# A change to a kernel

A Trainium2 kernel in raw Bass. Each change is traced through the code before it is run; then its result is given, and at the end why.

## The inputs

From the reference program:

~~~python
D_MODEL = 1024
BATCH = 1
SEQ = 2048
DEPTH = 1
PLE_DIM = 256
HEAD_DIM = 64
N_ATTN_HEADS = 8
ATTN_WIDTH = N_ATTN_HEADS * HEAD_DIM
DILATED_BRANCHES = ((128, 1), (512, 4), (2048, 16))
ATTN_BLOCK = 128
N_REL_BUCKETS = 32
REL_MAX_DISTANCE = 2048
SGU_GROUPS = 4
SGU_GROUP_WIDTH = 64
SGU_WIDTH = SGU_GROUPS * SGU_GROUP_WIDTH
SGU_CHUNK = 128
SSM_GROUP_CH = 16
SSM_WIDTH = 256
SSM_GROUPS = SSM_WIDTH // SSM_GROUP_CH
SSM_STATE = 64
MIX_WIDTH = ATTN_WIDTH + SGU_WIDTH + SSM_WIDTH
IN_WIDTH = 3 * ATTN_WIDTH + 2 * SGU_WIDTH + SSM_WIDTH
D_FF = 2816
FFN_CONV = 3
EPS = 1e-6
NEG_INF = -1e30
kernel_name = "hybrid_dilated_sgu_s5_block"
~~~

The reference program's inputs, by name, type and shape:

~~~text
x: float32 [1, 2048, 1024]
p: float32 [1, 1, 2048, 256]
rel_bias: float32 [32, 8]
norm_attn_g: float32 [1, 1024]
w_in: float32 [1, 1024, 2304]
sgu_ln_g: float32 [1, 256]
sgu_ln_b: float32 [1, 256]
sgu_w: float32 [1, 4, 128, 128]
sgu_b: float32 [1, 4, 128]
ssm_a_re: float32 [1, 16, 64]
ssm_a_im: float32 [1, 16, 64]
ssm_log_dt: float32 [1, 16]
ssm_b_re: float32 [1, 16, 64, 16]
ssm_b_im: float32 [1, 16, 64, 16]
ssm_c_re: float32 [1, 16, 16, 64]
ssm_c_im: float32 [1, 16, 16, 64]
ssm_d: float32 [1, 256]
ssm_glu_w: float32 [1, 256, 256]
ssm_glu_b: float32 [1, 256]
branch_norm_g: float32 [1, 1024]
w_out: float32 [1, 1024, 1024]
norm_ffn_g: float32 [1, 1024]
ffn_w_up: float32 [1, 1024, 5632]
ffn_conv_w: float32 [1, 3, 5632]
ffn_conv_b: float32 [1, 5632]
ffn_w_down: float32 [1, 2816, 1024]
norm_ple_g: float32 [1, 1024]
ple_w_gate: float32 [1, 1024, 1024]
ple_w_proj: float32 [1, 256, 1024]
final_norm_g: float32 [1024]
~~~

## The kernel

This version passes the check below. Parts that the changes do not touch are left out, as marked.

~~~python
from contextlib import ExitStack
import numpy as np
import concourse.bass as bass
from concourse import mybir
F32 = mybir.dt.float32
F32R = mybir.dt.float32r
I32 = mybir.dt.int32
ALU = mybir.AluOpType
ACT = mybir.ActivationFunctionType
AX = mybir.AxisListType
P = 128
EPS = 1e-6
# ... lines 13 to 18 stand in the diff
    def __enter__(self):
        return self
    def __exit__(self, *a):
        self.stack.__exit__(*a)
# ... lines 23 to 30 stand in the diff
        return [self.stack.enter_context(self.nc.psum_tensor(f"{self.name}_bank{i}", [P, BANK], F32)) for i in range(n)]
    def sem(self, name):
        self.semaphores.append(self.nc.alloc_semaphore(name=f"{self.name}_{name}"))
        return self.semaphores[-1]
    def sems(self, name, n):
        return [self.sem(f"{name}{i}") for i in range(n)]
# ... lines 37 to 39 left out
def chunk_loads(stage, name, tile, w):
    loaded = stage.sems(f"{name}_loaded", w.shape[0] // P)
    return [(tile[:, k, 0:w.shape[1]], w[k * P:(k + 1) * P, :], loaded[k]) for k in range(w.shape[0] // P)]
def normalise_and_transpose(nc, name, src, gain, hi, lo, ident, tokens, loads_ahead=()):
    D = src.shape[1]
    KC = D // P
    TILES = BANK // P
    GROUPS = min(4, tokens // BANK)
    steps = tokens // (GROUPS * BANK)
    with Stage(nc, name) as st:
        rows = st.sb("rows", [P, GROUPS, TILES, D])
        squares = st.sb("squares", [P, 2, D])
        mean_sq = st.sb("mean_sq", [P, GROUPS, TILES])
        rms = st.sb("rms", [P, GROUPS, TILES])
        rstd = st.sb("rstd", [P, GROUPS, TILES])
        g = st.sb("gain", [P, KC])
        bank = st.banks()
        tile_loaded = st.sems("tile_loaded", GROUPS * TILES)
        gain_loaded = st.sem("gain_loaded")
        mean_ready = st.sem("mean_ready")
# ... lines 60 to 64 left out
        hi_written = st.sem("hi_written")
        lo_written = st.sem("lo_written")
# ... lines 67 to 86 left out
            def root(i, s):
                for t in range(TILES):
                    done = s * TILES + t
                    act.wait_ge(tile_loaded[done], i * DMA + DMA)
                    act.wait_ge(mean_ready, i * (GROUPS * TILES) + (done - 1 if done >= 2 else 0))
                    nc.scalar.activation(squares[:, done % 2], rows[:, s, t], ACT.Square, scale=D ** -0.5,
                                         accum_out=mean_sq[:, s, t:t + 1]).then_inc(mean_ready, 1)
                act.wait_ge(mean_eps_ready, i * GROUPS + (s + 1))
                nc.scalar.activation(rms[:, s], mean_sq[:, s], ACT.Sqrt).then_inc(rms_ready, 1)
# ... lines 96 to 151 left out
BRANCHES = ((128, 1), (512, 4), (2048, 16))
HEAD = 64
ROW = HEAD + 2
# ... lines 155 to 179 left out
    chunk, residue = divmod(block, dil)
    return residue * (BRANCHES[2][0] // dil) + chunk * P
def attention(nc, qk_hi, qk_lo, v, bands, bands_stored, partial, ident):
    T = qk_hi.shape[2]
    PAIRS = qk_hi.shape[0] // 2
    NB = len(BRANCHES)
# ... lines 186 to 192 left out
    for _ in range(HEADS):
# ... lines 194 to 204 left out
        RING = 3
# ... lines 206 to 208 left out
        bank = st.banks()
# ... lines 210 to 213 left out
        vals_loaded, stored = st.sems("vals_loaded", NB), st.sems("stored", NB)
# ... lines 215 to 420 left out
    def __init__(self, engine, done, per_step=0, i=0, n=0):
        self.engine, self.done, self.base, self.n = engine, done, i * per_step, n
# ... lines 423 to 429 left out
STATE = 64
# ... lines 431 to 441 left out
        both = list(out.shape)
# ... lines 443 to 448 left out
    def __init__(self, nc, keep, p, ident):
        self.nc, self.p, self.ident = nc, p, ident
        self.Q = p["a_re"].shape[0] // 2
        self.C = keep.sb("C", [P, 2, self.Q, CH])
        self.powers = keep.sb("powers", [P, 2, self.Q, L + 1])
        self.b_factor = keep.sb("b_factor", [P, 2, self.Q])
    def allocate(self, st, bank):
        Q = self.Q
        self.bank = bank
# ... lines 458 to 521 left out
        for _ in range(HALVINGS):
# ... lines 523 to 538 left out
def project_in(nc, x, gain, w_in, qk_hi, qk_lo, z, rel_bias, bias_table, bias_lines, bands, bands_stored, parameters, ident):
    T, D = x.shape
    KC = D // P
    TILES = BANK // P
    G = T // BANK
    QK = qk_hi.shape[0] * P
    WIDE = 2 * P
    NH, NB = rel_bias.shape[1], len(BRANCHES)
# ... lines 547 to 559 left out
        rows = st.sb("rows", [P, TILES, D])
        squares = st.sb("squares", [P, 2, D])
        mean_sq, rms, rstd = (st.sb(n, [P, G, TILES]) for n in ("mean_sq", "rms", "rstd"))
        g_cols = st.sb("gain", [P, KC])
        w_raw = [st.sb(f"w{s}", [P, KC, WIDE]) for s in range(2)]
        w_hi = [st.sb(f"w_hi{s}", [P, KC, WIDE], F32R) for s in range(2)]
        w_lo = [st.sb(f"w_lo{s}", [P, KC, WIDE], F32R) for s in range(2)]
        RING = 4
# ... lines 568 to 572 left out
        bank = st.banks()
# ... lines 574 to 577 left out
        w_hi_ready, w_lo_ready = st.sem("w_hi_ready"), st.sem("w_lo_ready")
        mean_ready, eps_added, rms_ready, rstd_ready, rows_scaled = (
            st.sem(n) for n in ("mean_ready", "eps_added", "rms_ready", "rstd_ready", "rows_scaled"))
        transposed, hi_written, lo_written = st.sem("transposed"), st.sem("hi_written"), st.sem("lo_written")
        product_ready, copied = st.sem("product_ready"), st.sem("copied")
        result_hi_ready, result_lo_ready = st.sem("result_hi_ready"), st.sem("result_lo_ready")
        stored = st.sems("stored", RING)
# ... lines 585 to 650 left out
            def square(g, t):
                n = g * TILES + t
                act.wait_ge(x_loaded[t], (g + 1) * DMA)
                if n >= 2:
                    act.wait_ge(mean_ready, n - 1)
                nc.scalar.activation(squares[:, n % 2], rows[:, t], ACT.Square, scale=D ** -0.5,
                                     accum_out=mean_sq[:, g, t:t + 1]).then_inc(mean_ready, 1)
            def root(g):
                act.wait_ge(eps_added, g + 1)
                nc.scalar.activation(rms[:, g], mean_sq[:, g], ACT.Sqrt).then_inc(rms_ready, 1)
# ... lines 661 to 699 left out
            def scale_rows(g):
                dve.wait_ge(mean_ready, (g + 1) * TILES)
                nc.vector.tensor_scalar(mean_sq[:, g], mean_sq[:, g], EPS, None, ALU.add).then_inc(eps_added, 1)
                dve.wait_ge(rms_ready, g + 1)
                nc.vector.reciprocal(rstd[:, g], rms[:, g]).then_inc(rstd_ready, 1)
                dve.wait_ge(rstd_ready, g + 1)
                for t in range(TILES):
                    nc.vector.tensor_scalar(rows[:, t], rows[:, t], rstd[:, g, t:t + 1], None, ALU.mult).then_inc(rows_scaled, 1)
# ... lines 708 to 787 left out
def state_space(nc, u, p, parameters, mix, ident, loads_ahead):
    T, W = u.shape
    G = W // CH
# ... lines 791 to 794 left out
    with Stage(nc, "ssm") as st:
        C, powers, b_factor = parameters.C, parameters.powers, parameters.b_factor
        B = st.sb("B", [P, 2, Q, CH])
# ... lines 798 to 819 left out
        bank = st.banks()
        u_grouped = st.sem("u_grouped")
        params, u_loaded, toeplitz_copied, glu_loaded, stored = (st.sem(n) for n in ("params", "u_loaded", "toeplitz_copied", "glu_loaded", "stored"))
# ... lines 823 to 829 left out
        Y = U_rows
# ... lines 831 to 958 left out
        def _(dve):
# ... lines 960 to 1037 left out
            for n in range(HM * L // 2 + 2):
                if n < HM * L // 2:
# ... lines 1040 to 1046 stand in the diff
    SW = ssm_out.shape[1]
    GW = z.shape[1] // 2
    AW = D - SW - GW
    GROUPS = sgu["w"].shape[0]
    C = GW // GROUPS
# ... lines 1052 to 1054 left out
    RING = 4
# ... lines 1056 to 1058 left out
    z_tiles, ssm_tiles, x_tiles, h_tiles = (a.rearrange("(n p) d -> n p d", p=P) for a in (z, ssm_out, x, h))
    with Stage(nc, "mixed") as st:
        w_hi, w_lo = st.sb("w_hi", [P, KC, D], F32R), st.sb("w_lo", [P, KC, D], F32R)
        g = st.sb("gain", [P, KC])
        part = [st.sb(f"part{r}", [P, NB * heads // 2, PAIR]) for r in range(RING)]
        rows = [st.sb(f"rows{r}", [P, D]) for r in range(RING)]
# ... lines 1065 to 1067 left out
        squares = st.sb("squares", [P, D])
# ... lines 1069 to 1078 left out
        square = st.sb("square", [P, GROUPS, C])
# ... lines 1080 to 1083 left out
        bank = st.banks(2 * HALVES + HALVES + 2)
# ... lines 1085 to 1093 left out
        w_hi_ready, w_lo_ready = st.sem("w_hi_ready"), st.sem("w_lo_ready")
        loaded, stored = st.sems("loaded", RING), st.sems("stored", 2)
        drop_ready, weight_ready, chained, combined = (st.sem(n) for n in ("drop_ready", "weight_ready", "chained", "combined"))
        mean_ready, eps_added, rms_ready, rstd_ready, scaled = (
            st.sem(n) for n in ("mean_ready", "eps_added", "rms_ready", "rstd_ready", "scaled"))
# ... lines 1099 to 1108 left out
        def _(sp):
            def load_rows(i, j):
                at = bass.ds(i * RING + j, 1)
                sp.dma_start(part[j].rearrange("p (b g) d -> p b (g d)", b=NB), part_tiles[at].rearrange("a p b d -> (a p) b d")).then_inc(loaded[j], DMA)
                sp.dma_start(rows[j][:, AW + GW:D], ssm_tiles[at].rearrange("a p d -> (a p) d")).then_inc(loaded[j], DMA)
                sp.dma_start(resid[j][:, :], x_tiles[at].rearrange("a p d -> (a p) d")).then_inc(loaded[j], DMA)
# ... lines 1115 to 1128 left out
            sp.dma_start(ln_shift[:, :], sgu["ln_b"].unsqueeze(0).to_broadcast([P, GW])).then_inc(setup, DMA)
            sp.dma_start(shift_rows[:, :], sgu["b"].rearrange("g t -> t g"), allow_slow_non_contiguous=True).then_inc(setup, DMA)
            load_z(0, 1)
            load_rows(0, 0)
            load_rows(0, 1)
            load_z(0, 2)
            load_z(0, 3)
            for j in range(2, RING):
                load_rows(0, j)
            for j in range(RING, RING + 3):
                sp.wait_ge(gelu_ready, j - RING + 1)
                load_z(0, j)
# ... lines 1141 to 1148 stand in the diff
                    nc.scalar.activation(w_hi[:, k, :], w_raw[:, k, :], ACT.Identity, scale=g[:, k:k + 1]).then_inc(w_hi_ready, 1)
            def weigh(i, j):
                act.wait_ge(drop_ready, i * RING + (j + 1))
                act.wait_ge(combined, i * RING + j)
                nc.scalar.activation(weight[:, :, :], drop[:, :, :], ACT.Exp, scale=-1.0).then_inc(weight_ready, 1)
# ... lines 1154 to 1162 left out
            def root(i, j):
                act.wait_ge(combined, i * RING + (j + 1))
                act.wait_ge(gate_out, i * RING + (j + 1))
                act.wait_ge(mean_ready, i * (RING * NS) + j * NS)
                for n, (a, width) in enumerate(segments):
                    nc.scalar.activation(squares[:, a:a + width], rows[j % RING][:, a:a + width], ACT.Square, scale=width ** -0.5,
                                         accum_out=mean[:, n:n + 1]).then_inc(mean_ready, 1)
                act.wait_ge(eps_added, i * RING + (j + 1))
                act.wait_ge(rstd_ready, i * RING + j)
                nc.scalar.activation(rms[:, :], mean[:, :], ACT.Sqrt).then_inc(rms_ready, 1)
            def scale_rows(i, j):
                act.wait_ge(rstd_ready, i * RING + (j + 1))
                for n, (a, width) in enumerate(segments):
                    part_of_row = rows[j % RING][:, a:a + width]
                    nc.scalar.activation(part_of_row, part_of_row, ACT.Copy, scale=rstd[:, n:n + 1]).then_inc(scaled, 1)
# ... lines 1178 to 1182 left out
            def step(i, last):
                for j in range(RING):
                    if j + 2 < RING or not last:
                        weigh(i, j + 2)
                    if j + 3 < RING or not last:
                        gelu(i, j + 3)
                    if j + 2 < RING or not last:
                        root(i, j + 2)
                    if j + 3 < RING or not last:
                        deviation(i, j + 3)
                    if j + 1 < RING or not last:
# ... lines 1194 to 1199 stand in the diff
                gelu(0, j)
            split_weights(3, 6)
# ... lines 1202 to 1205 left out
            root(0, 0)
            scale_rows(0, 0)
# ... lines 1208 to 1385 left out
        def _(pool):
# ... lines 1387 to 1399 left out
            def step(i, last):
                for j in range(RING):
# ... lines 1402 to 1405 left out
                    pool.dma_start(h_tiles[bass.ds(i * RING + j, 1)].rearrange("a p d -> (a p) d"), result[j % 2][:, :]).then_inc(stored[j % 2], DMA)
# ... lines 1407 to 1410 left out
            for j in range(3):
                normalise_gate(0, j)
# ... lines 1413 to 1419 stand in the diff
    N_TAPS = conv_w.shape[0] + 1
    F = w_down.shape[0] // P
    HALVES = 2
    PART = T // HALVES
    TG = PART // BANK
    TILES = BANK // P
    NH = D // BANK
    PASSES = TG * NH
# ... lines 1428 to 1433 left out
    RING = 4
    RAW = 4
    SLOTS = 8
    SQUARE_AT, ROOT_AT = (10, 12, 14, 16), 18
    TURN_AT, FINISH_AT = (2, 6, 10, 14), (15, 17, 18, 20)
    FIRST = ((1, 2, 5, 3, 6, 7), (1, 5, 2, 3, 6, 7))
    LAST_SUMS = ((6, 7, 4), (7, 4, 6))
    SUM_OF = {5: 0, 6: 1, 3: 2, 7: 3}
    VALUE, GATE = 0, 1
    def products(h):
        yield from ((0, kind) for kind in FIRST[h])
# ... lines 1445 to 1450 left out
    LO_HALF, SUM_HALF = 4 * KH + 3, 3 * KH + 1
    LO_NEEDED = [{1: 2 * KH, 2: 2 * KH, 5: 4 * KH, 3: 4 * KH, **{kind: 4 * KH + n + 1 for n, kind in enumerate(last)}} for last in LAST_SUMS]
    up_cols = w_up.rearrange("(k p) n -> p k n", p=P)
    down_rows = w_down.rearrange("(f p) n -> p f n", p=P)
# ... lines 1455 to 1469 stand in the diff
        a_early = st.sb("a_early", [P, 4, BANK], F32R)
        sums = st.over("sums", [P, 4, BANK], F32, nc.sbuf_base - 4 * BANK * 4)
        a_late = st.sb("a_late", [P, 4, BANK], F32R)
        STRIPS = 4 * EDGE + 2 * TG * BANK
        plain = st.over("strips", [P, STRIPS], F32, nc.sbuf_base - 4 * BANK * 4)
        st.sb("strips_rest", [P, STRIPS - 4 * BANK])
        raw = [plain[:, s * 2 * EDGE:(s + 1) * 2 * EDGE].rearrange("p (n t) -> p n t", n=2) for s in range(2)]
        conv = plain[:, 4 * EDGE:].rearrange("p (n g t) -> p n g t", n=2, g=TG)
        late = st.sb("late", [P, TILES, BANK])
# ... lines 1479 to 1482 left out
        mean_sq, rms, rstd = (st.sb(n, [P, HALVES * TG, TILES]) for n in ("mean_sq", "rms", "rstd"))
        g_cols = st.sb("gain", [P, KC])
        a_hi = [tile[:, n] for tile in (a_early, a_late) for n in (0, 2)]
        a_lo = [tile[:, n] for tile in (a_early, a_late) for n in (1, 3)]
        bank = st.banks()
        gain_loaded, taps_loaded, taps_turned, taps_ready, edge_cleared = (
            st.sem(n) for n in ("gain_loaded", "taps_loaded", "taps_turned", "taps_ready", "edge_cleared"))
# ... lines 1490 to 1496 stand in the diff
            st.sem(n) for n in ("p1_kept", "p5_kept", "u2_kept", "value0_ready", "value1_ready", "gate1_ready"))
        gate0_ready, conv_started, conv_step, conv_ready, gelu_ready, act_ready = (
            st.sem(n) for n in ("gate0_ready", "conv_started", "conv_step", "conv_ready", "gelu_ready", "act_ready"))
        halo_read, halo_kept = st.sem("halo_read"), st.sem("halo_kept")
        act_stored = st.sems("act_stored", RING)
        a_loaded = st.sems("a_loaded", RAW)
        a_hi_ready, a_lo_ready, a_done, gathered, added = (st.sem(n) for n in ("a_hi_ready", "a_lo_ready", "a_done", "gathered", "added"))
        resid_loaded, stored = st.sem("resid_loaded"), st.sem("stored")
# ... lines 1505 to 1537 left out
        def feature(a):
            n, f = divmod(a, F)
            return n // PASSES, n % PASSES, f
# ... lines 1541 to 1551 stand in the diff
        def up_banks(h, f):
            return bank[4 * h + f % 2], bank[4 * h + 2], bank[4 * h + 3]
        def down_bank(h, p, t):
            return bank[4 * ((h + p + 1) % 2) + t]
        def weights(h, f, kind):
            block_of = w_raw[(h * UNITS + f) % 2].rearrange("p n (s k) c -> p n s (k c)", s=2)
            return {1: block_of[:, VALUE, 0], 2: block_of[:, VALUE, 1], 4: block_of[:, GATE, 1]}[kind]
        @block.sync
        def _(sp):
            def load_rows(h, grp):
                for t in range(TILES):
                    sp.dma_start(rows_of(h, grp, t), row_tiles[(h * TG + grp) * TILES + t]).then_inc(rows_loaded[grp][t], DMA)
            def load_w(W):
                h, u = divmod(W, UNITS)
                if u < F:
                    for n in range(2):
                        col = (n * F + u) * P
# ... lines 1569 to 1574 left out
            def load_w_after(W):
                h, u = divmod(W, UNITS)
                if W + 2 < HALVES * UNITS:
                    sp.wait_ge(w_lo_ready, operand_count(h, at[h][u, 4]) if u < F else unit_count(h, u - F))
                    load_w(W + 2)
            def load_a(a):
                h, p, f = feature(a)
                o = (h * F + f) * TG + p // NH
                if a >= h * PASSES * F + RAW:
                    sp.wait_ge(a_lo_ready, a - RAW + 1)
                else:
# ... lines 1586 to 1592 stand in the diff
                    for r in range(RING):
                        sp.wait_ge(act_stored[r], (h + 1) * F * TG // RING * DMA)
                elif n:
                    sp.wait_ge(stored, n * DMA)
# ... lines 1597 to 1604 stand in the diff
            load_w(1)
            for h in range(HALVES):
# ... lines 1607 to 1609 left out
                for a in range(first, first + RAW):
                    load_a(a)
                for p in range(PASSES):
                    if h + 1 < HALVES and p == 2:
                        sp.wait_ge(transposed, ((h + 1) * TG) * KH + KH)
                        load_rows(h + 1, 1)
                    for j, fs in enumerate(unit_features):
# ... lines 1617 to 1621 left out
                        if h + 1 < HALVES and p == 0 and j == 0:
                            sp.wait_ge(act_ready, (h + 1) * F * TG)
# ... lines 1624 to 1626 left out
                        if h + 1 == HALVES and p in (1, 2) and j != 2 and p * PER_PASS + j < 2 * PER_PASS + 4:
                            n = (p - 1) * (PER_PASS - 1) + j - (j > 2)
                            part, src, loaded = w_gate_loads[n]
                            if n == 0:
                                sp.wait_ge(product_done, HALVES * N)
                            sp.dma_start(part, src).then_inc(loaded, DMA)
        @block.scalar
# ... lines 1634 to 1640 stand in the diff
                                     accum_out=mean_sq[:, h * TG + grp, t:t + 1]).then_inc(mean_ready, 1)
# ... lines 1642 to 1653 stand in the diff
                act.wait_ge(transposed, (h * TG + 1) * KH + k + 1)
                nc.scalar.activation(exact[6][:, k], two[:, :], ACT.Identity, scale=g_cols[:, chunk:chunk + 1])
                nc.scalar.activation(x_hi[3][:, k], two[:, :], ACT.Identity, scale=g_cols[:, chunk:chunk + 1]).then_inc(hi_written, 1)
                act.wait_ge(x_summed, h * SUM_HALF + 3 * k + 1)
                nc.scalar.copy(x_hi[5][:, k], exact[5][:, k]).then_inc(hi_written, 1)
            def split_sums(h, n):
                kind = LAST_SUMS[h][n]
                act.wait_ge(x_summed, h * SUM_HALF + 3 * KH + (1 if kind == 4 else 0))
                if h and kind == 6:
                    act.wait_ge(a_lo_ready, last_of_half(h - 1))
                nc.scalar.copy(x_hi[kind], exact[kind][:, :, :]).then_inc(hi_written, 1)
            def split_operand(h, j):
                f, kind = order[h][j]
                if kind in SUM_OF:
                    act.wait_ge(w_summed, (h * F + f) * 4 + SUM_OF[kind] + 1)
                    src = sums[:, SUM_OF[kind]]
                else:
                    wait_raw(act, h * UNITS + f)
                    src = weights(h, f, kind)
                wait_slot_free(act, h, j)
                nc.scalar.copy(slot(h, j)[0], src).then_inc(w_hi_ready, 1)
            def split_unit(h, u):
                if u == DOWN_UNITS:
                    return
                W = h * UNITS + F + u
# ... lines 1679 to 1681 left out
                nc.scalar.copy(ring[:, first:first + n], w_raw[W % 2].rearrange("p n k c -> p (n k c)")[:, 0:n * BANK].rearrange("p (f c) -> p f c", c=BANK)
                               ).then_inc(w_hi_ready, 1)
            def split_a(a):
                h, p, f = feature(a)
                act.wait_ge(a_loaded[a % RAW], (a // RAW + 1) * DMA)
                if a >= h * PASSES * F + RING:
                    wait_feature_done(act, *divmod(a - RING, F))
                elif a % RING < 2:
# ... lines 1690 to 1696 stand in the diff
                dst, src, kept = {1: (raw[f % 2][:, VALUE, 2:2 + BANK], X, p1_kept), 5: (raw[f % 2][:, GATE, 2 + BANK:2 + PART], Z, p5_kept),
                                  6: (raw[f % 2][:, VALUE, 2 + BANK:2 + PART], X, u2_kept), 4: (raw[f % 2][:, GATE, 2:2 + BANK], X, gate0_ready)}[kind]
                act.wait_ge(product_done, h * N + at[h][f, kind] + 1)
                if kind == 1:
                    if n_f >= 2:
                        act.wait_ge(conv_ready, (n_f - 1) * 4)
                    if h:
                        act.wait_ge(halo_kept, F)
                        nc.scalar.copy(raw[f % 2][:, :, 0:2], halo[:, f]).then_inc(halo_read, 1)
                nc.scalar.copy(dst, src[:, :]).then_inc(kept, 1)
            def start_conv(h, f, c):
                n_f = h * F + f
                n, tg = CONVS[c]
                if n_f:
                    act.wait_ge(act_ready, (n_f - 1) * TG + tg + 1)
                if (n, tg) == (GATE, 0):
                    src = up_banks(h, f)[0][:, :]
                else:
                    act.wait_ge({0: value0_ready, 1: value1_ready, 3: gate1_ready}[c], n_f + 1)
                    src = raw[f % 2][:, n, 2 + tg * BANK:2 + (tg + 1) * BANK]
                if h and f == 0 and c == 0:
                    act.wait_ge(transposed, (h + 1) * TG * KH)
                nc.scalar.activation(conv[:, n, tg], src, ACT.Identity, scale=taps[:, 2, n * F + f:n * F + f + 1],
                                     bias=taps[:, 3, n * F + f:n * F + f + 1]).then_inc(conv_started, 1)
# ... lines 1721 to 1735 stand in the diff
                split_second_group(0, k)
            for j in range(2, 4):
# ... lines 1738 to 1743 left out
            for h in range(HALVES):
# ... lines 1745 to 1774 left out
                for p in range(PASSES):
                    for j, fs in enumerate(unit_features):
# ... lines 1777 to 1780 left out
                        for f in fs:
# ... lines 1782 to 1784 left out
                            if h + 1 < HALVES and p % 2 == 0 and f in SQUARE_AT:
                                square(h + 1, p // 2, SQUARE_AT.index(f))
# ... lines 1787 to 1793 stand in the diff
                                split_sums(h + 1, FINISH_AT.index(f) - 1)
        @block.vector
# ... lines 1796 to 1803 stand in the diff
                for t in range(TILES):
                    nc.vector.tensor_scalar(rows_of(h, grp, t), rows_of(h, grp, t), rstd[:, n, t:t + 1], None, ALU.mult).then_inc(rows_scaled, 1)
            def split_first_group(h, k):
                one, two = turn_banks(h, 0, k)
                for i, (src, chunk, kind) in enumerate(((one, k, 1), (two, KH + k, 2))):
                    dve.wait_ge(hi_written, h * LO_HALF + 2 * k + i + 1)
                    nc.vector.scalar_tensor_tensor(x_lo[kind][:, k], src[:, :], g_cols[:, chunk:chunk + 1],
                                                   x_hi[kind][:, k].bitcast(F32), ALU.mult, ALU.subtract).then_inc(lo_written, 1)
            def split_second_group(h, k):
                one, two = turn_banks(h, 1, k)
                scale_one, scale_two = g_cols[:, k:k + 1], g_cols[:, KH + k:KH + k + 1]
# ... lines 1815 to 1820 stand in the diff
                nc.vector.scalar_tensor_tensor(x_lo[3][:, k], two[:, :], scale_two, x_hi[3][:, k].bitcast(F32), ALU.mult, ALU.subtract).then_inc(lo_written, 1)
                dve.wait_ge(x_summed, summed + 1)
                nc.vector.tensor_tensor(b22, b22, t1, ALU.subtract).then_inc(x_summed, 1)
                dve.wait_ge(hi_written, h * LO_HALF + 2 * KH + 2 * k + 2)
                nc.vector.tensor_tensor(x_lo[5][:, k], t1, x_hi[5][:, k].bitcast(F32), ALU.subtract).then_inc(lo_written, 1)
            def sum_last(h):
                t4 = exact[4][:, :, :]
                dve.wait_ge(x_summed, h * SUM_HALF + 3 * KH)
                nc.vector.tensor_tensor(t4, t4, exact[6][:, :, :], ALU.subtract).then_inc(x_summed, 1)
# ... lines 1830 to 1833 left out
            def sum_weights(h, f, which):
                W = h * UNITS + f
# ... lines 1836 to 1854 left out
            def split_operand(h, j):
                f, kind = order[h][j]
                src = sums[:, SUM_OF[kind]] if kind in SUM_OF else weights(h, f, kind)
                hi, lo = slot(h, j)
                dve.wait_ge(w_hi_ready, operand_count(h, j))
                nc.vector.tensor_tensor(lo, src, hi.bitcast(F32), ALU.subtract).then_inc(w_lo_ready, 1)
            def split_unit(h, u):
                if u == DOWN_UNITS:
                    return
                W = h * UNITS + F + u
                n, first = len(unit_features[u % PER_PASS]), unit_region(h, u)
                dve.wait_ge(w_hi_ready, unit_count(h, u))
                nc.vector.tensor_tensor(ring[:, first + 4:first + 4 + n], w_raw[W % 2].rearrange("p n k c -> p (n k c)")[:, 0:n * BANK].rearrange("p (f c) -> p f c", c=BANK),
# ... lines 1868 to 1875 stand in the diff
                n, tg, src, kept, ready = {2: (VALUE, 0, Y, p1_kept, value0_ready), 3: (VALUE, 1, Z, u2_kept, value1_ready),
                                           7: (GATE, 1, X, p5_kept, gate1_ready)}[kind]
                dst = raw[f % 2][:, n, 2 + tg * BANK:2 + (tg + 1) * BANK]
                dve.wait_ge(product_done, h * N + at[h][f, kind] + 1)
                dve.wait_ge(kept, n_f + 1)
                nc.vector.tensor_tensor(dst, src[:, :], dst, ALU.add).then_inc(ready, 1)
# ... lines 1882 to 1898 left out
            def multiply(h, f, tg):
# ... lines 1900 to 1902 left out
                if h and o < h * F * TG + RING:
                    dve.wait_ge(stored, h * PASSES * DMA)
                dve.wait_ge(gelu_ready, o + 1)
                nc.vector.tensor_tensor(act_out[:, o % RING, :], conv[:, VALUE, tg], conv[:, GATE, tg], ALU.mult).then_inc(act_ready, 1)
            def add_resid(h, p):
                n = h * PASSES + p
                dve.wait_ge(resid_loaded, (n + 1) * DMA)
                for t in range(TILES):
# ... lines 1911 to 1922 stand in the diff
                split_operand(0, j)
            for k in range(KH):
# ... lines 1925 to 1939 left out
            for h in range(HALVES):
# ... lines 1941 to 1983 left out
                for p in range(PASSES):
                    for j, fs in enumerate(unit_features):
# ... lines 1986 to 1991 left out
                        for f in fs:
# ... lines 1993 to 2005 left out
                            if h + 1 < HALVES and p == 3 and f in FINISH_AT[1:]:
                                split_sums(h + 1, FINISH_AT.index(f) - 1)
            add_resid(HALVES - 1, PASSES - 1)
        @block.tensor
        def _(pe):
            def turn(h, grp, k):
# ... lines 2012 to 2023 stand in the diff
                for out, chunk in zip(turn_banks(h, grp, k), (k, KH + k)):
                    for t in range(TILES):
                        mm = pe.transpose(out[:, t * P:(t + 1) * P], rows_of(h, grp, t)[:, chunk * P:(chunk + 1) * P], ident[:, :])
                mm.then_inc(transposed, 1)
            def multiply(h, j):
                f, kind = order[h][j]
                n_f = h * F + f
                X, Y, Z = up_banks(h, f)
                out = {2: Y, 5: Z, 3: Z}.get(kind, X)
# ... lines 2033 to 2038 stand in the diff
                if kind == 1 and f >= 2:
# ... lines 2040 to 2071 left out
            def down(h, p):
                for j, fs in enumerate(unit_features):
# ... lines 2074 to 2076 left out
                    for i, f in enumerate(fs):
# ... lines 2078 to 2092 left out
                        if h + 1 < HALVES and p % 2 == 1 and f in TURN_AT:
                            turn(h + 1, p // 2, TURN_AT.index(f))
            for k in range(KH):
# ... lines 2096 to 2101 stand in the diff
            turn(0, 1, 0)
            turn(0, 1, 1)
# ... lines 2104 to 2113 left out
        def _(pool):
            def store_act(o):
                f, tg = o // TG % F, o % TG
                col = o // TG // F * PART + tg * BANK
# ... lines 2118 to 2132 left out
def embed_and_finish(nc, h, p, norm_gain, w_gate, w_gate_loads, w_embed, final_gain, out, ident):
    T, D = h.shape
    KC, PC = D // P, p.shape[1] // P
    W = D + PC * P
    RING = 4
# ... lines 2138 to 2140 left out
    h_tiles, p_tiles, out_tiles = (a.rearrange("(n p) d -> n p d", p=P) for a in (h, p, out))
    w_chunks = [(True, k) for k in range(PC)] + [(False, k) for k in range(KC)]
    with Stage(nc, "finish") as st:
        w_hi, w_lo = st.sb("w_hi", [P, PC + KC, D], F32R), st.sb("w_lo", [P, PC + KC, D], F32R)
        g_in, g_out = st.sb("g_in", [P, KC]), st.sb("g_out", [P, D])
        rows = [st.sb(f"rows{r}", [P, W]) for r in range(RING)]
        turned_hi = [st.sb(f"turned_hi{s}", [P, KC + PC, P], F32R) for s in range(2)]
        turned_lo = [st.sb(f"turned_lo{s}", [P, KC + PC, P], F32R) for s in range(2)]
        squares = [st.sb(f"squares{s}", [P, D]) for s in range(2)]
# ... lines 2150 to 2153 left out
        bank = st.banks(2 * HALVES + TURNS)
# ... lines 2155 to 2158 left out
        w_raw = [part for part, _, _ in w_embed_loads + w_gate_loads]
        w_loaded = [loaded for _, _, loaded in w_embed_loads + w_gate_loads]
        w_hi_ready, w_lo_ready = st.sem("w_hi_ready"), st.sem("w_lo_ready")
        rows_loaded, stored = st.sems("rows_loaded", RING), st.sems("stored", 2)
        transposed, hi_ready, lo_ready = st.sem("transposed"), st.sem("hi_ready"), st.sem("lo_ready")
        row_mean_ready, result_mean_ready = st.sem("row_mean_ready"), st.sem("result_mean_ready")
        eps_added, rms_ready, rstd_ready = st.sem("eps_added"), st.sem("rms_ready"), st.sem("rstd_ready")
# ... lines 2166 to 2178 left out
            def load_rows(i, j):
                sp.dma_start(rows[j][:, 0:D], h_tiles[bass.ds(i * RING + j, 1)].rearrange("a p d -> (a p) d")).then_inc(rows_loaded[j], DMA)
                sp.dma_start(rows[j][:, D:W], p_tiles[bass.ds(i * RING + j, 1)].rearrange("a p d -> (a p) d")).then_inc(rows_loaded[j], DMA)
# ... lines 2182 to 2294 left out
        def _(pe):
# ... lines 2296 to 2303 left out
            def products(i, j, half):
# ... lines 2305 to 2309 left out
                for n, (embed, k) in enumerate(w_chunks):
                    out, chunk = (embed_bank, KC + k) if embed else (gate_bank, k)
# ... lines 2312 to 2336 left out
def hybrid_block(nc, x, p, rel_bias, bias_table, w, out):
    T, D = x.shape
    KC = D // P
    AW = 512
    SW = 256
    FC = w["ffn_w_down"].shape[0] // P
# ... lines 2343 to 2349 left out
    partial = scratch("branch_results", [len(BRANCHES), T, AW // HEAD * ROW])
    ssm_out = scratch("ssm_out", [T, SW])
    h1, h2 = scratch("after_mixers", [T, D]), scratch("after_ffn", [T, D])
    act_rows = scratch("ffn_act", [FC, P, T])
# ... lines 2354 to 2376 stand in the diff
    from concourse.bass_utils import run_bass_kernel_spmd
    nc = bacc.Bacc("TRN2", target_bir_lowering=False, num_devices=1)
    arrays, aps = {}, {}
    inputs = {name: np.ascontiguousarray(a) for name, a in inputs.items()}
    inputs["bias_table"] = bucket_table()
    for name, a in inputs.items():
# ... lines 2383 to 2385 left out
    whole = ("x", "p", "rel_bias", "bias_table", "final_norm_g")
# ... lines 2387 to 2390 left out
~~~

## The check

Each version is built for the chip and then run in the instruction-level simulator with its race detector on. The run must end, and the outputs must be finite and agree with the reference within bounds. A version can fail by a data race, a semaphore race, a deadlock, NaN or inf, wrong values, a read of memory that it has not written, or a refusal by the build. The simulator fills memory that was never written with NaN and refuses most reads of bytes that still belong to an earlier tile.

## Change 1, to the kernel above

~~~diff
--- before.py
+++ after.py
@@ -13,6 +13,11 @@
 DMA = 16
 BANK = 512
 LINE = 512
+class RowsAhead:
+    def __init__(self, nc, keep, tiles):
+        self.mean_sq = keep.sb("ahead_mean_sq", [P, tiles])
+        self.loaded, self.mean_ready = keep.sems("ahead_loaded", tiles), keep.sem("ahead_mean_ready")
+        self.tiles, self.rows = tiles, None
 class Stage:
     def __init__(self, nc, name):
         self.nc, self.name, self.stack, self.semaphores = nc, name, ExitStack(), []
@@ -23,8 +28,8 @@
         if self.semaphores and a[0] is None:
             self.nc.clear_and_free_semaphores(self.semaphores)
             self.nc.all_engine_barrier()
-    def sb(self, name, shape, dt=F32):
-        return self.stack.enter_context(self.nc.sbuf_tensor(f"{self.name}_{name}", shape, dt, align_bytes=LINE if dt == F32R else 32))
+    def sb(self, name, shape, dt=F32, align=32):
+        return self.stack.enter_context(self.nc.sbuf_tensor(f"{self.name}_{name}", shape, dt, align_bytes=LINE if dt == F32R else align))
     def over(self, name, shape, dt, offset):
         return self.nc.alloc_sbuf_tensor_at(f"{self.name}_{name}", shape, dt, offset=offset)
     def banks(self, n=8):
@@ -1040,7 +1045,7 @@
                     add_glu_bias(n)
                 if n >= 2:
                     apply_gate(n - 2)
-def mix_and_project(nc, partial, z, sgu, ssm_out, x, gain, w_raw, w_loads, h, ident):
+def mix_and_project(nc, partial, z, sgu, ssm_out, x, gain, w_raw, w_loads, h, rows_ahead, ident):
     NB, T, _ = partial.shape
     D = x.shape[1]
     KC = D // P
@@ -1141,8 +1146,18 @@
             with sp.Fori(1, steps - 1) as i:
                 step(i, False)
             step(steps - 1, True)
+            sp.wait_ge(w_lo_ready, KC)
+            for t in range(rows_ahead.tiles):
+                sp.wait_ge(stored[t % 2], (t // 2 + 1) * DMA)
+                sp.dma_start(rows_ahead.rows[:, t], h_tiles[t]).then_inc(rows_ahead.loaded[t], DMA)
         @block.scalar
         def _(act):
+            def square_ahead(t):
+                act.wait_ge(rows_ahead.loaded[t], DMA)
+                if t:
+                    act.wait_ge(rows_ahead.mean_ready, t)
+                nc.scalar.activation(squares[:, :], rows_ahead.rows[:, t], ACT.Square, scale=D ** -0.5,
+                                     accum_out=rows_ahead.mean_sq[:, t:t + 1]).then_inc(rows_ahead.mean_ready, 1)
             def split_weights(first, end):
                 for k in range(first, end):
                     act.wait_ge(w_loaded[k], DMA)
@@ -1194,6 +1209,9 @@
                         split_rows(i, j + 1)
                     if j + 2 < RING or not last:
                         scale_rows(i, j + 2)
+                    if last and j >= 2:
+                        for t in range((j - 2) * RING, (j - 1) * RING):
+                            square_ahead(t)
             act.wait_ge(gain_loaded, DMA)
             split_weights(0, 3)
             for j in range(2):
@@ -1413,7 +1431,7 @@
             run(pool, step)
             for s in range(2):
                 pool.wait_ge(stored[s], steps * RING // 2 * DMA)
-def feed_forward(nc, h1, gain, w_up, conv_w, conv_b, w_down, h2, act_rows, w_gate_loads, shared, ident):
+def feed_forward(nc, h1, gain, w_up, conv_w, conv_b, w_down, h2, act_rows, w_gate_loads, shared, shared_at, rows_ahead, ident):
     T, D = h1.shape
     KC = D // P
     KH = KC // 2
@@ -1455,15 +1473,20 @@
     row_tiles = h1.rearrange("(n p) d -> n p d", p=P)
     EDGE = PART + 2
     with Stage(nc, "ffn") as st:
-        halves_of = shared.rearrange("p (o s k t) -> p o s k t", o=2, s=2, k=KH)
-        own, exact = {}, {}
-        for kind in (3, 4, 5, 6, 7):
-            own[kind] = st.sb(f"x{kind}", [P, 2, KH, BANK], F32R)
+        x_hi, x_lo, exact = {}, {}, {}
+        for kind in (1, 2, 4, 5):
+            own = st.sb(f"x{kind}", [P, 2, KH, BANK], F32R)
+            x_hi[kind], x_lo[kind] = own[:, 0], own[:, 1]
+            if kind in (4, 5):
+                exact[kind] = st.over(f"exact{kind}", [P, KH, BANK], F32, nc.sbuf_base - KH * BANK * 4)
+        spare_later = st.over("a_raw_later", [P, RAW, BANK], F32, nc.sbuf_base - 2 * KH * BANK * 4)
+        spare = st.over("a_raw", [P, RAW, BANK], F32, shared_at + 2 * KH * BANK * 4)
+        a_raw = [spare, spare_later]
+        quarters = shared.rearrange("p (s k t) -> p s k t", s=4, k=KH)
+        x_hi[3], x_lo[3], x_hi[6], x_hi[7] = (quarters[:, n] for n in range(4))
+        for kind in (6, 7):
+            x_lo[kind] = st.sb(f"x_lo{kind}", [P, KH, BANK], F32R)[:, :, :]
             exact[kind] = st.over(f"exact{kind}", [P, KH, BANK], F32, nc.sbuf_base - KH * BANK * 4)
-            if kind == 6:
-                a_raw = st.over("a_raw", [P, RAW, BANK], F32, nc.sbuf_base - 2 * KH * BANK * 4)
-        x_hi = {1: halves_of[:, 0, 0], 2: halves_of[:, 1, 0], **{kind: t[:, 0] for kind, t in own.items()}}
-        x_lo = {1: halves_of[:, 0, 1], 2: halves_of[:, 1, 1], **{kind: t[:, 1] for kind, t in own.items()}}
         squares = exact[7].rearrange("p k t -> p (k t)").rearrange("p (s d) -> p s d", s=2)
         ring = st.sb("ring", [P, 2 * SLOTS, BANK], F32R)
         w_raw = [st.sb(f"w{s}", [P, 2, KC, P]) for s in range(2)]
@@ -1490,7 +1513,8 @@
         rows_loaded = [st.sems(f"rows_loaded{g}_", TILES) for g in range(2)]
         mean_ready, eps_added, rms_ready, rstd_ready, rows_scaled = (
             st.sem(n) for n in ("mean_ready", "eps_added", "rms_ready", "rstd_ready", "rows_scaled"))
-        transposed, x_summed, hi_written, lo_written = (st.sem(n) for n in ("transposed", "x_summed", "hi_written", "lo_written"))
+        transposed, x_kept, x_summed, hi_written, lo_written = (
+            st.sem(n) for n in ("transposed", "x_kept", "x_summed", "hi_written", "lo_written"))
         w_loaded = st.sems("w_loaded", 2)
         w_summed, w_hi_ready, w_lo_ready, product_done = (st.sem(n) for n in ("w_summed", "w_hi_ready", "w_lo_ready", "product_done"))
         p1_kept, p5_kept, u2_kept, value0_ready, value1_ready, gate1_ready = (
@@ -1541,11 +1565,9 @@
         def last_of_half(h):
             return (h + 1) * PASSES * F
         def rows_of(h, grp, t):
-            if h == 0 and grp == 1:
-                return late.rearrange("p t n -> p (t n)")[:, t * D:(t + 1) * D] if t < 2 else plain[:, (t - 2) * D:(t - 1) * D]
+            if h == 0:
+                return rows_ahead.rows[:, grp * TILES + t]
             return plain[:, 2 * EDGE + t * D:2 * EDGE + (t + 1) * D]
-        def rows_count(h, grp):
-            return (h + 1) * DMA
         def turn_banks(h, grp, k):
             first = 2 * k if h == 0 and grp == 0 else 4 + 2 * k % 4
             return bank[first], bank[first + 1]
@@ -1586,7 +1608,7 @@
                     sp.wait_ge(product_done, h * N + at[h][F - 1, 6] + 1)
                 sp.wait_ge(act_stored[o % RING], (o // RING + 1) * DMA)
                 col = h * PART + p // NH * BANK
-                sp.dma_start(a_raw[:, a % RAW], act_rows[f][:, col:col + BANK]).then_inc(a_loaded[a % RAW], DMA)
+                sp.dma_start(a_raw[h][:, a % RAW], act_rows[f][:, col:col + BANK]).then_inc(a_loaded[a % RAW], DMA)
             def load_resid(h, p):
                 n = h * PASSES + p
                 if p == 0:
@@ -1597,8 +1619,6 @@
                 row = h * PART + p // NH * BANK
                 sp.dma_start(resid[:, :, :],
                              h1[row:row + BANK, p % NH * BANK:(p % NH + 1) * BANK].rearrange("(t p) n -> p t n", p=P)).then_inc(resid_loaded, DMA)
-            load_rows(0, 0)
-            load_rows(0, 1)
             load_w(0)
             sp.dma_start(tap_rows[:, 0:N_TAPS - 1, :], conv_w.rearrange("n (f p) -> f n p", p=P)).then_inc(taps_loaded, DMA)
             sp.dma_start(tap_rows[:, N_TAPS - 1, :], conv_b.rearrange("(f p) -> f p", p=P)).then_inc(taps_loaded, DMA)
@@ -1634,7 +1654,8 @@
         def _(act):
             def square(h, grp, t):
                 n = (h * TG + grp) * TILES + t
-                act.wait_ge(rows_loaded[grp][t], rows_count(h, grp))
+                act.wait_ge(rows_loaded[grp][t], DMA)
+                n -= TG * TILES
                 if n >= 2:
                     act.wait_ge(mean_ready, n - 1)
                 nc.scalar.activation(squares[:, n % 2], rows_of(h, grp, t), ACT.Square, scale=D ** -0.5,
@@ -1642,12 +1663,13 @@
             def root(h, grp):
                 act.wait_ge(eps_added, h * TG + grp + 1)
                 nc.scalar.activation(rms[:, h * TG + grp], mean_sq[:, h * TG + grp], ACT.Sqrt).then_inc(rms_ready, 1)
-            def split_first_group(h, k):
-                one, two = turn_banks(h, 0, k)
+            def round_first_group(h, k):
                 act.wait_ge(transposed, h * TG * KH + k + 1)
-                for src, chunk, kind, kept in ((one, k, 1, 5), (two, KH + k, 2, 4)):
-                    nc.scalar.activation(exact[kept][:, k], src[:, :], ACT.Identity, scale=g_cols[:, chunk:chunk + 1])
+                for src, chunk, kind in zip(turn_banks(h, 0, k), (k, KH + k), (1, 2)):
                     nc.scalar.activation(x_hi[kind][:, k], src[:, :], ACT.Identity, scale=g_cols[:, chunk:chunk + 1]).then_inc(hi_written, 1)
+            def keep_first_group(h, k):
+                for src, chunk, kept in zip(turn_banks(h, 0, k), (k, KH + k), (5, 4)):
+                    nc.scalar.activation(exact[kept][:, k], src[:, :], ACT.Identity, scale=g_cols[:, chunk:chunk + 1]).then_inc(x_kept, 1)
             def split_second_group(h, k):
                 one, two = turn_banks(h, 1, k)
                 chunk = KH + k
@@ -1690,7 +1712,7 @@
                     act.wait_ge(w_lo_ready, operand_count(h, at[h][F - 1, 7]))
                 else:
                     act.wait_ge(conv_ready, (h * F + F - 1) * 4)
-                nc.scalar.copy(a_hi[a % RING], a_raw[:, a % RAW]).then_inc(a_hi_ready, 1)
+                nc.scalar.copy(a_hi[a % RING], a_raw[h][:, a % RAW]).then_inc(a_hi_ready, 1)
             def keep(h, f, kind):
                 n_f = h * F + f
                 X, Y, Z = up_banks(h, f)
@@ -1721,15 +1743,13 @@
             def gelu(h, f, tg):
                 act.wait_ge(conv_ready, (h * F + f) * 4 + 3 + tg)
                 nc.scalar.activation(conv[:, GATE, tg], conv[:, GATE, tg], ACT.Gelu_apprx_tanh).then_inc(gelu_ready, 1)
-            for t in range(TILES):
-                square(0, 0, t)
             root(0, 0)
+            root(0, 1)
             act.wait_ge(gain_loaded, DMA)
             for k in range(KH):
-                split_first_group(0, k)
-            for t in range(TILES):
-                square(0, 1, t)
-            root(0, 1)
+                round_first_group(0, k)
+            for k in range(KH):
+                keep_first_group(0, k)
             for j in range(2):
                 split_operand(0, j)
             for k in range(KH):
@@ -1787,7 +1807,8 @@
                             if h + 1 < HALVES and p % 2 == 0 and f == ROOT_AT:
                                 root(h + 1, p // 2)
                             if h + 1 < HALVES and p == 1 and f in TURN_AT:
-                                split_first_group(h + 1, TURN_AT.index(f))
+                                round_first_group(h + 1, TURN_AT.index(f))
+                                keep_first_group(h + 1, TURN_AT.index(f))
                             if h + 1 < HALVES and p == 3 and f in TURN_AT:
                                 split_second_group(h + 1, TURN_AT.index(f))
                             if h + 1 < HALVES and p == 3 and f in FINISH_AT[1:]:
@@ -1796,8 +1817,12 @@
         def _(dve):
             def scale_rows(h, grp):
                 n = h * TG + grp
-                dve.wait_ge(mean_ready, (n + 1) * TILES)
-                nc.vector.tensor_scalar(mean_sq[:, n], mean_sq[:, n], EPS, None, ALU.add).then_inc(eps_added, 1)
+                if h:
+                    dve.wait_ge(mean_ready, (grp + 1) * TILES)
+                else:
+                    dve.wait_ge(rows_ahead.mean_ready, (grp + 1) * TILES)
+                squared = mean_sq[:, n] if h else rows_ahead.mean_sq[:, grp * TILES:(grp + 1) * TILES]
+                nc.vector.tensor_scalar(mean_sq[:, n], squared, EPS, None, ALU.add).then_inc(eps_added, 1)
                 dve.wait_ge(rms_ready, n + 1)
                 nc.vector.reciprocal(rstd[:, n], rms[:, n]).then_inc(rstd_ready, 1)
                 dve.wait_ge(rstd_ready, n + 1)
@@ -1815,6 +1840,7 @@
                 t1, b22, t3 = exact[5][:, k], exact[6][:, k], exact[7][:, k]
                 summed = h * SUM_HALF + 3 * k
                 dve.wait_ge(transposed, (h * TG + 1) * KH + k + 1)
+                dve.wait_ge(x_kept, (h + 1) * 2 * KH if h else 2 * k + 2)
                 nc.vector.scalar_tensor_tensor(t1, one[:, :], scale_one, t1, ALU.mult, ALU.subtract).then_inc(x_summed, 1)
                 dve.wait_ge(hi_written, h * LO_HALF + 2 * KH + 2 * k + 1)
                 nc.vector.scalar_tensor_tensor(t3, one[:, :], scale_one, b22, ALU.mult, ALU.subtract).then_inc(x_summed, 1)
@@ -1868,8 +1894,9 @@
                                         ring[:, first:first + n].bitcast(F32), ALU.subtract).then_inc(w_lo_ready, 1)
             def split_a(a):
                 r = a % RING
+                h = feature(a)[0]
                 dve.wait_ge(a_hi_ready, a + 1)
-                nc.vector.tensor_tensor(a_lo[r], a_raw[:, a % RAW], a_hi[r].bitcast(F32), ALU.subtract).then_inc(a_lo_ready, 1)
+                nc.vector.tensor_tensor(a_lo[r], a_raw[h][:, a % RAW], a_hi[r].bitcast(F32), ALU.subtract).then_inc(a_lo_ready, 1)
             def add(h, f, kind):
                 n_f = h * F + f
                 X, Y, Z = up_banks(h, f)
@@ -1911,12 +1938,12 @@
                     dve.wait_ge(gathered, n * TILES + t + 1)
                     nc.vector.tensor_tensor(resid[:, t, :], down_bank(h, p, t)[:, :], resid[:, t, :], ALU.add).then_inc(added, 1)
             scale_rows(0, 0)
+            scale_rows(0, 1)
             dve.wait_ge(gain_loaded, DMA)
             for k in range(KH):
                 split_first_group(0, k)
             dve.wait_ge(taps_turned, 1)
             nc.vector.tensor_copy(taps[:, :, :], bank[3][:, 0:N_TAPS * 2 * F].rearrange("p (n f) -> p n f", f=2 * F)).then_inc(taps_ready, 1)
-            scale_rows(0, 1)
             sum_weights(0, 0, 0)
             sum_weights(0, 0, 1)
             for j in range(2):
@@ -2012,12 +2039,15 @@
                 pe.wait_ge(rows_scaled, (h * TG + grp + 1) * TILES)
                 if h == 0 and grp == 1 and k < 2:
                     pe.wait_ge(lo_written, 2 * (k + 2) + 2)
+                    pe.wait_ge(x_kept, 2 * (k + 2) + 2)
                 if h and k < 2:
                     pe.wait_ge(added, ((h - 1) * PASSES + 2 * grp + 1) * TILES)
                 if h and grp == 0 and k >= 2:
                     pe.wait_ge(lo_written, h * LO_HALF + 2 * (k - 1))
+                    pe.wait_ge(x_kept, h * 2 * KH + 2 * (k - 1))
                 if h and grp == 1 and k < 2:
                     pe.wait_ge(lo_written, h * LO_HALF + 2 * KH)
+                    pe.wait_ge(x_kept, (h + 1) * 2 * KH)
                 if grp == 1 and k >= 2:
                     pe.wait_ge(x_summed, h * SUM_HALF + 3 * (k - 1))
                     pe.wait_ge(lo_written, h * LO_HALF + 2 * KH + 2 * (k - 1))
@@ -2033,6 +2063,8 @@
                 pe.wait_ge(w_lo_ready, operand_count(h, j))
                 if f == 0:
                     pe.wait_ge(lo_written, h * LO_HALF + LO_NEEDED[h][kind])
+                if h == 0 and j < 3:
+                    pe.wait_ge(x_kept, 2 if j == 0 else 2 * KH)
                 if h and j == 0:
                     pe.wait_ge(x_summed, h * SUM_HALF + 3 * KH)
                     pe.wait_ge(lo_written, h * LO_HALF + 4 * KH)
@@ -2096,6 +2128,7 @@
                 turn(0, 0, k)
             pe.wait_ge(taps_loaded, 2 * DMA)
             pe.wait_ge(lo_written, 2 * KH)
+            pe.wait_ge(x_kept, 4)
             for n in range(N_TAPS):
                 mm = pe.transpose(bank[3][:, n * 2 * F:(n + 1) * 2 * F], tap_rows[:, n, :], ident[0:2 * F, 0:2 * F])
             mm.then_inc(taps_turned, 1)
@@ -2354,23 +2387,27 @@
     with Stage(nc, "whole") as whole:
         ident = whole.sb("ident", [P, P])
         bands_stored = whole.sem("bands_stored")
+        rows_ahead = RowsAhead(nc, whole, KC)
         ssm = {k[4:]: v for k, v in w.items() if k.startswith("ssm_")}
         ssm_parameters = StateParameters(nc, whole, ssm, ident)
         make_identity(nc, ident)
         project_in(nc, x, w["norm_attn_g"], w["w_in"], qk_hi, qk_lo, z, rel_bias, bias_table, bias_lines, bands, bands_stored, ssm_parameters, ident)
         attention(nc, qk_hi, qk_lo, z[:, 0:AW], bands, bands_stored, partial, ident)
         with Stage(nc, "mixers") as st:
-            w_out = st.sb("w_out", [P, KC, D])
+            w_out = st.sb("w_out", [P, KC, D], align=LINE)
+            shared_at = nc.sbuf_base - KC * D * 4
+            rows_ahead.rows = st.over("rows_ahead", [P, KC, D], F32, shared_at)
             w_out_loads = chunk_loads(st, "w_out", w_out, w["w_out"])
             state_space(nc, z[:, AW + 2 * SW:], ssm, ssm_parameters, ssm_out, ident, w_out_loads)
             mix_and_project(nc, partial, z[:, AW:AW + 2 * SW], {k[4:]: v for k, v in w.items() if k.startswith("sgu_")}, ssm_out,
-                            x, w["branch_norm_g"], w_out, w_out_loads, h1, ident)
+                            x, w["branch_norm_g"], w_out, w_out_loads, h1, rows_ahead, ident)
         with Stage(nc, "tail") as tail:
             shared = tail.sb("shared", [P, KC * D], F32R)
+            assert nc.sbuf_base - KC * D * 4 == shared_at
             w_gate = tail.over("w_gate", [P, KC, D], F32, nc.sbuf_base - KC * D * 4)
             w_gate_loads = chunk_loads(tail, "w_gate", w_gate, w["ple_w_gate"])
             feed_forward(nc, h1, w["norm_ffn_g"], w["ffn_w_up"], w["ffn_conv_w"], w["ffn_conv_b"], w["ffn_w_down"], h2, act_rows,
-                         w_gate_loads, shared, ident)
+                         w_gate_loads, shared, shared_at, rows_ahead, ident)
             embed_and_finish(nc, h2, p, w["norm_ple_g"], w_gate, w_gate_loads, w["ple_w_proj"], w["final_norm_g"], out, ident)
 def kernel(**inputs):
     import concourse.bacc as bacc
~~~

### Trace

1. Hunks in order.
 - `RowsAhead`: `mean_sq` [P,8], eight `loaded` semaphores and `mean_ready`, kept in the "whole" stage.
 - `Stage.sb`: an `align` argument.
 - `mix_and_project`: SP reloads eight stored `h` tiles over `w_out`; ACT `square_ahead` in the last step.
 - `feed_forward` memory: x1, x2, x4, x5 own 16 KiB each, x_lo6 and x_lo7 own 8 KiB each; `shared` becomes x_hi3, x_lo3, x_hi6, x_hi7; `a_raw` is a pair.
 - `x_kept` semaphore; `rows_of` and `square` for half 0; half-0 row loads removed.
 - ACT: `split_first_group` becomes `round_first_group` plus `keep_first_group`.
 - DVE: `scale_rows`, a new wait in `split_second_group`, `split_a`, start order.
 - PE: `x_kept` waits in `turn`, `multiply` and before the taps.
 - `hybrid_block`: `align=LINE`, `shared_at`, the assert.

2. Space and address. Before: five x tiles of 2*4*512*4 = 16 KiB, 80 KiB. After: 4*16 + 2*8 = 80 KiB. The whole stage grows by 32 bytes, plus 512-byte padding. Does the assert hold? `w_out` and `shared` are both 8*1024*4 = 32 KiB, both aligned to 512, both first in a stage opened at the same base. The address is equal.

3. Early reload over `w_out`. Could SP overwrite weights still being read? `sp.wait_ge(w_lo_ready, KC)` needs all eight chunks split; the low part subtracts the high one, so both readers are done. Could SP read `h` too early? The store is `.then_inc(stored[j % 2], DMA)`; tile 5 needs stored[1] >= 48, its third store. Two stores sharing a semaphore would break that count if both were in flight; the result-buffer reuse wait is left out. SP reaches this after its own last step, and the final pool wait of 8*DMA per semaphore shows the cumulative count. Nothing printed contradicts it.

4. Can ACT stall the stores that SP waits for? At j = 2 of the last step ACT has already issued weigh, gelu, root and deviation for every tile, and `split_rows(i, 3)`. Tiles 0 to 7 belong to the first two steps (RING 4), long before step 3. SP's last-step waits are left out, but no ACT work for a tile follows j = 2. No cycle appears.

5. `squares` overwritten by t = 0 without a wait on `mean_ready`? The last `root(3,3)` ran at j = 1 and waited `eps_added`, which DVE raises after the means. So earlier squares are finished; t >= 1 waits `mean_ready` t. The final square is not awaited inside the stage; the stage ends at `all_engine_barrier()`, whose body is not printed, and DVE later waits for 8 before using the last four means.

6. Half-0 startup. DVE `scale_rows(0,0)` waits rows_ahead.mean_ready 4, adds EPS into `mean_sq[:,0]` (eps_added 1), and ACT `root(0,0)` answers with rms_ready 1. Then eps_added 2, `root(0,1)`, rms_ready 2. ACT issues both roots back to back in the same order, so it closes. rows_scaled reaches 4, then 8, as `turn` expects.

7. Do the quarters of `shared` destroy rows? Tiles 0,1 lie under x_hi3; 2,3 under x_lo3; 4,5 under x_hi6; 6,7 under x_hi7. x_hi3 is first written after `transposed` >= 4+0+1 = 5, so all four group-0 turns have read tiles 0 to 3. x_hi6 and x_hi7 wait x_summed 12, which follows DVE's wait for transposed 8. Every row has been read by then.

8. PSUM at startup. Group 0 uses banks 0,1 up to 6,7. `turn(0,1,0)` rewrites 4,5 (k = 2): lo_written 6 and x_kept 6. k = 1 rewrites 6,7: 8 and 8. Taps use bank 3 (k = 1): x_kept 4. Product j = 0 uses bank 0: x_kept 2; j = 1 and 2 wait 8. Each writer waits for both readers.

9. DVE: `t1 = exact[5][:, k]` now waits x_kept 2k+2; `exact[4]` is read in `sum_last` after k = 3, so x_kept was 8. In half 1 the wait is 16. hi_written still rises by two per k, so its constants hold.

10. Half-1 turns: k = 2 reuses banks 4,5 after x_kept 10, k = 3 reuses 6,7 after 12; `turn(1,1,k<2)` waits 16. `down(0,2)` writes banks 4 to 7 with no new `x_kept` wait. Does it overtake `keep_first_group(1,3)`? That keep is issued at f = 14 of pass 1, while feature 0 of pass 2 is eight features later and the ring holds four, so its `a_hi` copy comes after it. ACT is strict FIFO in the Trainium skill's tensor-engine page, and PE needs the low part made from that copy. The exact waits in `down` are left out.

11. Half-1 squares: n runs 0 to 7, and `mean_ready` starts at 0 because half 0 no longer raises it. The first square, in exact[7] (x_lo7), waits for its row load; the printed `act_ready` wait of F*TG in pass 0 covers the last kind-7 read if the load follows it. rows_loaded is raised once, matching `DMA`.

12. `a_raw`. Half 0: offset 16 KiB in `shared`, 8 KiB, exactly x_hi6; the load waits for the last kind-6 product, and the rewrite of x_hi6 waits `a_lo_ready`. Half 1: x_hi5, 8 KiB, under the same kind-6 wait. Does kind 5 finish before kind 6? `FIRST` puts 5 before 6 in both halves for f = 0; the order for f = F-1 is left out. `w_gate` overwrites `shared` only after product_done HALVES*N, and half 1's a_raw is no longer there.

13. Concurrent PSUM reads. DVE `split_first_group` reads a bank after hi_written, and ACT `keep_first_group` reads the same bank with no order against it. In half 0 ACT rounds eight banks first, so DVE is likely past each bank. In half 1 the keep follows two rounds, so ACT and DVE can overlap on one bank. The Trainium skill's PSUM page counts two engines reading one bank and quadrant as a collision. Both are reads and no data conflict; whether the race detector rejects it is not shown.

14. Weighing. Counts, addresses and overwrite waits agree. The riskiest new access, the rows under `shared`, is closed by the `transposed` and `x_summed` waits. The remaining exposure is the unordered ACT and DVE reads of one bank in step 13, then the unseen kind order in step 12. The forecast is a pass, with a data race as the main alternative.

Verdict before the run: it passes the check (chance of passing: 66 in 100).

### Result

The version failed with a data race.

~~~text
PsumBankConflict: PSUM bank conflict (core 0): Activation READ(ffn_bank0) and the earlier DVE READ(ffn_bank0) both use PSUM bank 0, partitions 0-31, and nothing orders them: the earlier instruction is DVE instruction #1774 and engine Activation is only synchronized with DVE instructions through #1768.
Prior Instruction I-16350 : DVE TensorScalarPtr wait:S[ffn_hi_written]>=1 out=[dt.float32r@ffn_x1_set+2048:[[4096, 128], [1, 512]]] in=[dt.float32@ffn_bank0_set:[[512, 128], [1, 512]], dt.float32@ffn_gain_set:[[8, 128], [1, 1]], dt.float32@ffn_x1_set:[[4096, 128], [1, 512]]] op0=AluOpType.mult reverse0=False op1=AluOpType.subtract reverse1=False apply_transpose=False is_tensor_scalar_addr=False is_scalar_tensor_tensor=True is_tensor_tensor_scan=False negate_second_output=False  update:S[ffn_lo_written]++1
Current Instruction I-13537 : ACT Activation out=[dt.float32@ffn_exact5_12711_set:[[2048, 128], [1, 512]]] in=[dt.float32@ffn_bank0_set:[[512, 128], [1, 512]], 0, dt.float32@ffn_gain_set:[[8, 128], [1, 1]], 0] func=ActivationFunctionType.Identity  update:S[ffn_x_kept]++1
~~~

## Trying a fix

Step 13 found it: ACT's `keep_first_group(0, 0)`, `I-13537`, and DVE's `split_first_group`, `I-16350`, read `ffn_bank0`; ACT knows DVE only through #1768, not #1774. Half 0 needs keeping after `lo_written`; half 1 has the same slip and needs the low part after `x_kept`.

~~~diff
--- before.py
+++ after.py
@@ -1669,5 +1669,7 @@
                     nc.scalar.activation(x_hi[kind][:, k], src[:, :], ACT.Identity, scale=g_cols[:, chunk:chunk + 1]).then_inc(hi_written, 1)
             def keep_first_group(h, k):
-                for src, chunk, kept in zip(turn_banks(h, 0, k), (k, KH + k), (5, 4)):
+                for i, (src, chunk, kept) in enumerate(zip(turn_banks(h, 0, k), (k, KH + k), (5, 4))):
+                    if h == 0:
+                        act.wait_ge(lo_written, 2 * k + i + 1)
                     nc.scalar.activation(exact[kept][:, k], src[:, :], ACT.Identity, scale=g_cols[:, chunk:chunk + 1]).then_inc(x_kept, 1)
             def split_second_group(h, k):
@@ -1833,4 +1835,6 @@
                 for i, (src, chunk, kind) in enumerate(((one, k, 1), (two, KH + k, 2))):
                     dve.wait_ge(hi_written, h * LO_HALF + 2 * k + i + 1)
+                    if h:
+                        dve.wait_ge(x_kept, h * 2 * KH + 2 * k + i + 1)
                     nc.vector.scalar_tensor_tensor(x_lo[kind][:, k], src[:, :], g_cols[:, chunk:chunk + 1],
                                                    x_hi[kind][:, k].bitcast(F32), ALU.mult, ALU.subtract).then_inc(lo_written, 1)
~~~

In half 0 all rounds precede the keeps, so ACT's waits for 1 to 8 close without a cycle. In half 1 DVE waits for `x_kept` 9 to 16, and the keeps follow the rounds with no wait between, so no cycle is added; `lo_written` again implies that the bank was kept. No space or increment changes. The main risk is a later fault, such as the unseen kind order behind `a_raw`. Chance of passing: 80 in 100.

The patched version passed the check.

The run confirms that the pair is ordered in both halves; the patched version was not run on a chip. The patch cures the fault. It gives up the overlap of keeping and low part on one bank: in half 0 ACT keeps a bank after DVE has read it, and in half 1 DVE again waits for the keep. The half-1 wait was not tested alone. The message names only half 0, and DVE's half-1 calls stand in left-out lines, so the slip in half 1 is inferred from the printed functions.

## Why change 1 failed

The deciding rule is in the message and the Trainium skill's PSUM page: two engines on one bank and quadrant must be ordered, reads against reads included.

The removed `split_first_group` on ACT issued the `exact[kept]` read before the `x_hi` read that raised `hi_written`, so DVE's wait ordered both ACT reads ahead of its own.

On a chip, overlapping ScalarE and VectorE reads raised `PSUM_COLLISION` and mostly returned wrong data. Whether this half-0 pair overlaps in time was not run.

The trace in hindsight. Step 13 reached the pair and then discounted it: "Both are reads and no data conflict; whether the race detector rejects it is not shown." The page that it cites says that reads against reads collide and return wrong data. "DVE is likely past each bank" is a timing guess, not an order.

The printed code settled it: `keep_first_group` has no wait at all, and `round_first_group` waits only on `transposed`.

Step 14 then ranked a fault certain on the dependence graph as a mere alternative. Step 8's closing covers PE writers against readers; it says nothing of the two readers against each other. Step 12's open kind order is no shown fault, and the patched version keeps those lines.

To carry over. When a change moves one engine's PSUM read after the increment that releases another engine's read of the same bank, look for a semaphore ordering the two reads; on this chip two engines' reads of one bank and quadrant also conflict when nothing orders them.
